# A change to a kernel

A Trainium2 kernel in Tile for eight cores. Each change is traced through the code before it is run; then its result is given, and at the end why.

## The inputs

From the reference program:

~~~python
D_MODEL = 1024
BATCH = 1
SEQ = 1024
DEPTH = 1
D_MIX = D_MODEL
A_HEADS = 8
A_HEAD_DIM = 64
D_A = A_HEADS * A_HEAD_DIM
B_GROUPS = 8
B_GROUP_DIM = 64
D_B = B_GROUPS * B_GROUP_DIM
D_IN = 2 * D_A + D_B
CHUNK = 128
N_EXPERTS = 64
TOP_K = 8
N_EXPERT_GROUPS = 8
TOPK_GROUPS = 4
D_EXPERT = 256
D_SHARED = 256
ROUTED_SCALE = 2.5
EXPERT_BLOCK = 128
EPS = 1e-6
kernel_name = "hybrid_sgu_fnet_moe_encoder"
_drawn_inputs = setup_float32
def setup_float32(seed: int = 0) -> dict:
    key = jax.random.key(0)
    ks = jax.random.split(key, 22)
    f32 = jnp.float32
    L = DEPTH
    def nrm(k, shape, scale):
        return jax.random.normal(k, shape, f32) * scale
    return {
        "x": jax.random.normal(ks[0], (BATCH, SEQ, D_MODEL), f32),
        "norm1_g": 1.0 + nrm(ks[1], (L, D_MODEL), 0.01),
        "w_in": nrm(ks[2], (L, D_MODEL, D_IN), D_MODEL ** -0.5),
        "sgu_ln_g": 1.0 + nrm(ks[3], (L, D_A), 0.01),
        "sgu_ln_b": nrm(ks[4], (L, D_A), 0.02),
        "w_spatial": nrm(ks[5], (L, A_HEADS, CHUNK, CHUNK), CHUNK ** -0.5),
        "b_spatial": 1.0 + nrm(ks[6], (L, A_HEADS, CHUNK), 0.01),
        "out_norm_a_g": 1.0 + nrm(ks[7], (L, D_A), 0.01),
        "out_norm_b_g": 1.0 + nrm(ks[8], (L, D_B), 0.01),
        "w_out": nrm(ks[9], (L, D_MIX, D_MODEL), D_MIX ** -0.5),
        "norm2_g": 1.0 + nrm(ks[10], (L, D_MODEL), 0.01),
        "w_router": nrm(ks[11], (L, D_MODEL, N_EXPERTS), D_MODEL ** -0.5),
        "router_bias": nrm(ks[12], (L, N_EXPERTS), 0.01),
        "w_gate": nrm(ks[13], (L, N_EXPERTS, D_MODEL, D_EXPERT), D_MODEL ** -0.5),
        "w_up": nrm(ks[14], (L, N_EXPERTS, D_MODEL, D_EXPERT), D_MODEL ** -0.5),
        "w_down": nrm(ks[15], (L, N_EXPERTS, D_EXPERT, D_MODEL), D_EXPERT ** -0.5),
        "ws_gate": nrm(ks[16], (L, D_MODEL, D_SHARED), D_MODEL ** -0.5),
        "ws_up": nrm(ks[17], (L, D_MODEL, D_SHARED), D_MODEL ** -0.5),
        "ws_down": nrm(ks[18], (L, D_SHARED, D_MODEL), D_SHARED ** -0.5),
        "final_norm_g": 1.0 + nrm(ks[19], (D_MODEL,), 0.01),
    }
def setup_float32(seed=0):
    import zlib
    import numpy as np
    out = dict(_drawn_inputs(seed))
    spreads = {}
    factors = {}
    for name, (base, spread) in spreads.items():
        noise = np.random.default_rng([zlib.crc32(name.encode()), seed]).standard_normal(out[name].shape)
        drawn = base * np.exp(spread * noise) if base else spread * noise
        out[name] = __import__('jax').numpy.asarray(drawn.astype(out[name].dtype))
    for name, factor in factors.items():
        out[name] = (out[name] * factor).astype(out[name].dtype)
    return out
def setup_inputs():
    return {k: jnp.asarray(v).astype(jnp.bfloat16) for k, v in setup_float32(0).items()}
~~~

## The kernel

This version passes the check below.

~~~python
import ml_dtypes
import numpy as np
from concourse import bass, mybir
from concourse.libnrt import PhysicalAddress, get_dma_mask_from_physical, logical_to_physical_core_id
BF = mybir.dt.bfloat16
F16 = mybir.dt.float16
F32 = mybir.dt.float32
I32 = mybir.dt.int32
U32 = mybir.dt.uint32
OP = mybir.AluOpType
AF = mybir.ActivationFunctionType
AX = mybir.AxisListType
ALL = ("core_a", "core_b", "hbm")
G8 = [list(range(8))]
EPS = 1e-6
NB = 2
HC = 128
CAP = NB * HC
CC = HC // 16
def input_shard_spec():
    return {
        "x": (None, ALL, None),
        "w_gate": (None, ALL, None, None),
        "w_up": (None, ALL, None, None),
        "w_down": (None, ALL, None, None),
    }
def _tables():
    bf = ml_dtypes.bfloat16
    k = np.arange(1024)
    ang = 2 * np.pi * ((k[:, None] * k[None, :]) % 1024) / 1024.0
    C, S = np.cos(ang) / 16.0, np.sin(ang) / 16.0
    dft = np.zeros((8, 128, 8, 256), np.float32)
    for c in range(8):
        for t in range(8):
            dft[c, :, t, 0:128] = C[t * 128:(t + 1) * 128, c * 128:(c + 1) * 128]
            dft[c, :, t, 128:256] = S[t * 128:(t + 1) * 128, c * 128:(c + 1) * 128]
    d = np.arange(64)
    a64 = 2 * np.pi * ((d[:, None] * d[None, :]) % 64) / 64.0
    cd = np.kron(np.eye(2), np.cos(a64)) / 16.0
    sd = -np.kron(np.eye(2), np.sin(a64)) / 16.0
    i = np.arange(128)
    ident = np.eye(128)
    upper = (i[:, None] < i[None, :]).astype(np.float32)
    ones = np.ones((128, 128))
    rep = (i[:, None] % 16 == i[None, :] % 16).astype(np.float32)
    cst = np.concatenate([ident, cd, sd, upper, ones, rep], axis=1).astype(np.float16)
    sel = np.zeros((8, 512), np.float32)
    for h in range(8):
        sel[h, h * 64:(h + 1) * 64] = 1
    fc = np.zeros((128, 128), np.float32)
    fc[:, 0:16] = np.arange(16)[None, :]
    tri = (np.arange(8)[None, :] < np.arange(8)[:, None]).astype(np.float32)
    fc[:, 16:80] = tri.reshape(1, 64)
    fc[:, 80:88] = i[:, None] + 128 * np.arange(8)[None, :] + 1
    fc[:, 88:96] = (i[:, None] // 16 == np.arange(8)[None, :])
    fc[:, 96] = 1025 + i
    fc[:, 97] = 1153 + i
    fc[:, 98:114] = np.arange(16)[None, :] - 256
    return dft.astype(np.float16), cst, sel.astype(bf), fc
def kernel(tc, ins, outs):
    nc = tc.nc
    dft_np, cst_np, sel_np, fc_np = _tables()
    dft_d = nc.inline_tensor(dft_np, name="dft_tab")
    cst_d = nc.inline_tensor(cst_np, name="cst_tab")
    sel_d = nc.inline_tensor(sel_np, name="sel_tab")
    fc_d = nc.inline_tensor(fc_np, name="fc_tab")
    part = nc.dram_tensor("part", [1280, 1024], BF)
    dall = nc.dram_tensor("dall", [8, 128, 1024], F16)
    pid = nc.sync.partition_id()
    V, S, T, P, SY = nc.vector, nc.scalar, nc.tensor, nc.gpsimd, nc.sync
    with tc.sbuf_pool(name="sb", bufs=1) as sb, tc.sbuf_pool(name="rot", bufs=2) as rot, \
            tc.psum_pool(name="p1", bufs=4) as p1, tc.psum_pool(name="p2", bufs=2) as p2:
        def b1(shape, dtype=F32, name="b1"):
            return p1.tile(shape, dtype, tag="b1", name=name)
        def b2(shape, dtype=F32, name="b2"):
            return p2.tile(shape, dtype, tag="b2", name=name)
        def st(shape, dtype, name):
            return sb.tile(shape, dtype, name=name)
        ph1 = tc.sbuf_pool(name="ph1", bufs=1)
        ph1p = ph1.__enter__()
        def st1(shape, dtype, name):
            return ph1p.tile(shape, dtype, name=name)
        def expert_tiles(e, pool):
            res = []
            for lst, nm, src, shp in ((wg, "wg", "w_gate", [128, 8, 256]), (wu, "wu", "w_up", [128, 8, 256]),
                                      (wd, "wd", "w_down", [128, 2, 1024])):
                t = pool.tile(shp, BF, name="%s%d" % (nm, e))
                lst.append(t)
                res.append((t, src, e))
            return res
        def load_part(p, after=None):
            big(p[0][:], ins[p[1]][0, p[2]].rearrange("(k p) n -> p k n", p=128), after)
        def load_expert(e, pool, after=None):
            for p in expert_tiles(e, pool):
                load_part(p, after)
        e2w, scat, last_y = [], [], [None]
        paced, depth = [], [3]
        def big(out, in_, after=None):
            d = SY.dma_start(out=out, in_=in_)
            if after is not None:
                tc.add_manual_dep(d.ins, after.ins.name,
                                  mybir.DependencyInfo(mybir.DependencyClass.Sync, mybir.DependencyReason.DATA),
                                  reason="let the exchange go first")
            if len(paced) >= depth[0]:
                tc.add_manual_dep(d.ins, paced[-depth[0]].ins.name,
                                  mybir.DependencyInfo(mybir.DependencyClass.Sync, mybir.DependencyReason.DATA),
                                  reason="pace the loads")
            paced.append(d)
        x = st([128, 1024], BF, "x")
        SY.dma_start(out=x[:], in_=ins["x"][0])
        cst = st([128, 768], F16, "cst")
        S.dma_start(out=cst[:], in_=cst_d[:, :])
        vec = st1([24, 128], BF, "vec")
        S.dma_start(out=vec[0:8, :], in_=ins["norm1_g"][0].rearrange("(k p) -> k p", p=128))
        warm = st([128, 1], F32, "warm")
        V.memset(warm[:], 0.25)
        S.activation(warm[:], warm[:], AF.Gelu)
        zero = st([128, 1024], BF, "zero")
        V.memset(zero[:], 0.0)
        wtile = zero[:, 0:512]
        def warm_pe(n):
            pwm = b1([128, 512])
            for i in range(n):
                T.matmul(pwm[:], lhsT=wtile[:, 0:128], rhs=wtile, start=(i == 0), stop=(i == n - 1))
        warm_pe(14)
        win = st1([128, 8, 1536], BF, "win")
        win_v = ins["w_in"][0].rearrange("(k p) n -> p k n", p=128)
        def load_win(c0):
            for k0 in (0, 4):
                big(win[:, k0:k0 + 4, c0:c0 + 512], win_v[:, k0:k0 + 4, c0:c0 + 512])
        load_win(1024)
        SY.dma_start(out=vec[8:16, :], in_=ins["norm2_g"][0].rearrange("(k p) -> k p", p=128))
        SY.dma_start(out=vec[16:20, :], in_=ins["out_norm_a_g"][0].rearrange("(k p) -> k p", p=128))
        SY.dma_start(out=vec[20:24, :], in_=ins["out_norm_b_g"][0].rearrange("(k p) -> k p", p=128))
        load_win(512)
        rows = st1([1, 3072], BF, "rows")
        SY.dma_start(out=rows[:, 2048:2560], in_=ins["sgu_ln_g"][0:1, :])
        SY.dma_start(out=rows[:, 2560:3072], in_=ins["sgu_ln_b"][0:1, :])
        wsp = st1([128, 8, 128], BF, "wsp")
        SY.dma_start(out=wsp[:], in_=ins["w_spatial"][0].rearrange("h (a b) q -> (h a) b q", b=8))
        sel = st1([8, 512], BF, "sel")
        SY.dma_start(out=sel[:], in_=sel_d[:, :])
        bsp = st1([8, 128], BF, "bsp")
        SY.dma_start(out=bsp[:], in_=ins["b_spatial"][0])
        dft = st1([128, 8, 256], F16, "dft")
        big(dft[:], dft_d[bass.ds(pid, 1)].rearrange("o p t f -> (o p) t f"))
        big(win[:, 0:4, 0:512], win_v[:, 0:4, 0:512])
        wout = st1([128, 8, 1024], BF, "wout")
        wr = st([128, 8, 64], BF, "wr")
        rb = st([128, 64], BF, "rb")
        fc = st([128, 128], F32, "fc")
        wsgu = st([128, 8, 512], BF, "wsgu")
        wsd = st([128, 2, 1024], BF, "wsd")
        wg, wu, wd = [], [], []
        def load_shared(after):
            big(wsgu[:, :, 0:256], ins["ws_gate"][0].rearrange("(k p) n -> p k n", p=128), after)
            big(wsgu[:, :, 256:512], ins["ws_up"][0].rearrange("(k p) n -> p k n", p=128), after)
            big(wsd[:], ins["ws_down"][0].rearrange("(k p) n -> p k n", p=128), after)
        def load_rest(after):
            big(win[:, 4:8, 0:512], win_v[:, 4:8, 0:512], after)
            SY.dma_start(out=rows[:, 0:1024], in_=ins["norm2_g"][0:1, :])
            SY.dma_start(out=rows[:, 1024:2048], in_=ins["final_norm_g"][:].unsqueeze(0))
            wout_v = ins["w_out"][0].rearrange("(k p) n -> p k n", p=128)
            for k0 in (0, 2, 4, 6):
                big(wout[:, k0:k0 + 2, :], wout_v[:, k0:k0 + 2, :])
            SY.dma_start(out=wr[:], in_=ins["w_router"][0].rearrange("(k p) n -> p k n", p=128))
            SY.dma_start(out=rb[:], in_=ins["router_bias"][0].partition_broadcast(128))
            SY.dma_start(out=fc[:], in_=fc_d[:, :])
            for e in range(2):
                load_expert(e, sb)
            e2w.extend(expert_tiles(2, sb))
            load_part(e2w[0])
        gub = [[st([128, CAP], F32, "gu%d%d" % (i, j)) for j in range(2)] for i in range(2)]
        for i in range(2):
            for j in range(2):
                P.memset(gub[i][j][:], 0.0)
        ident = cst[:, 0:128]
        cdm, sdm = cst[:, 128:256], cst[:, 256:384]
        upper, ones, repm = cst[:, 384:512], cst[:, 512:640], cst[:, 640:768]
        identf = st([128, 128], F32, "identf")
        P.tensor_copy(identf[:], ident)
        wrf = st([128, 8, 64], F32, "wrf")
        identb = st([128, 128], BF, "identb")
        V.tensor_copy(identb[:], ident)
        pv = b1([128, 8], BF)
        T.transpose(pv[:], vec[0:8, :], identb[0:8, 0:8])
        gcol = st([128, 24], F32, "gcol")
        g1t = st([128, 8], F32, "g1t")
        V.tensor_copy(g1t[:], pv[:])
        g1c, g2c, gac, gbc = g1t[:], gcol[:, 8:16], gcol[:, 16:20], gcol[:, 20:24]
        mhalf_t = st([128, 1], F32, "mhalf")
        P.memset(mhalf_t[:], -0.5)
        mhalf = mhalf_t[:]
        def rstd_of(ss, n, name):
            r = st([128, 1], F32, name)
            V.tensor_scalar(r[:], ss, 1.0 / n, EPS, OP.mult, OP.add)
            P.tensor_tensor(r[:], r[:], mhalf, OP.pow)
            return r
        junk = st([128, 1024], BF, "junk")
        ss1 = st([128, 1], F32, "ss1")
        S.activation(junk[:], x[:], AF.Square, accum_out=ss1[:])
        r1 = rstd_of(ss1[:], 1024, "r1")
        xs = st1([128, 1024], F16, "xs")
        S.activation(xs[:, 0:512], x[:, 0:512], AF.Copy, scale=r1[:])
        V.tensor_scalar(xs[:, 512:1024], x[:, 512:1024], r1[:], None, OP.mult)
        px = b1([128, 8, 128], F16)
        for k in range(8):
            T.transpose(px[:, k, :], xs[:, k * 128:(k + 1) * 128], ident)
        xT = st1([128, 8, 128], F16, "xT")
        for k0 in (0, 4):
            V.tensor_tensor(xT[:, k0:k0 + 4, :], px[:, k0:k0 + 4, :],
                            g1c[:, k0:k0 + 4].unsqueeze(2).to_broadcast([128, 4, 128]), OP.mult)
        def proj(c0):
            ps = b1([128, 512])
            for k in range(8):
                T.matmul(ps[:], lhsT=xT[:, k, :], rhs=win[:, k, c0:c0 + 512], start=(k == 0), stop=(k == 7))
            return ps
        pz = proj(1024)
        zb = st1([128, 512], F16, "zb")
        S.copy(zb[:, 0:256], pz[:, 0:256])
        zcopy = V.tensor_copy(zb[:, 256:512], pz[:, 256:512])
        load_rest(zcopy)
        zall = st1([128, 8, 512], F16, "zall")
        with tc.collective(replica_groups=G8, shared_outs=[zall[:]], sems=1) as cc:
            (rs,) = cc.sems
            n = cc.remote_dma_broadcast_einops(zall[:], zb[:], remote_sem=rs, repeat="R p f -> S p R f")
            cc.wait_inc(rs, n, acquire=[zall[:]])
        g2r = st([128, 1024], BF, "g2r")
        fg = st([128, 1024], BF, "fg")
        lng = st1([128, 512], BF, "lng")
        lnb = st1([128, 512], BF, "lnb")
        oner = st1([1, 128], BF, "oner")
        V.memset(oner[:], 1.0)
        def row_bcast(i):
            dst = (lng[:], lnb[:], g2r[:, 0:512], g2r[:, 512:1024], fg[:, 0:512], fg[:, 512:1024])[i]
            c0 = (2048, 2560, 0, 512, 1024, 1536)[i]
            pr0 = b1([128, 512])
            T.matmul(pr0[:], lhsT=oner[:], rhs=rows[:, c0:c0 + 512], start=True, stop=True)
            S.copy(dst, pr0[:])
        row_bcast(0)
        row_bcast(1)
        pvv = proj(512)
        v = st1([128, 512], F32, "v")
        S.activation(v[:], pvv[:], AF.Gelu)
        wst = st1([128, 8, 128], BF, "wst")
        pw = b1([128, 8, 128], BF)
        for h_ in range(8):
            T.transpose(pw[:, h_, :], wsp[:, h_, :], identb[:])
        V.tensor_copy(wst[:].rearrange("q h (a b) -> q b h a", b=8), pw[:].rearrange("q b (h a) -> q b h a", h=8))
        pv2 = b1([128, 24], BF)
        T.transpose(pv2[:], vec[:], identb[0:24, 0:24])
        V.tensor_copy(gcol[:], pv2[:])
        bst = st([128, 6], F32, "bst")
        V.bn_stats(bst[:], v[:])
        mv = st([128, 2], F32, "mv")
        V.bn_aggr(mv[:], bst[:])
        rv = st([128, 1], F32, "rv")
        V.tensor_scalar(rv[:], mv[:, 1:2], EPS, None, OP.add)
        P.tensor_tensor(rv[:], rv[:], mhalf, OP.pow)
        vn = st1([128, 512], F32, "vn")
        V.scalar_tensor_tensor(vn[:], v[:], mv[:, 0:1], lng[:], OP.subtract, OP.mult)
        vl = st1([128, 512], F16, "vl")
        V.scalar_tensor_tensor(vl[:], vn[:], rv[:], lnb[:], OP.mult, OP.add)
        ab = st1([128, 4, 256], F16, "ab")
        for j2 in range(2):
            pab = b1([128, 2, 256])
            for jj in range(2):
                j = j2 * 2 + jj
                for t in range(8):
                    T.matmul(pab[:, jj, :], lhsT=zall[:, t, j * 128:(j + 1) * 128], rhs=dft[:, t, :],
                             start=(t == 0), stop=(t == 7))
            if j2 == 0:
                V.tensor_copy(ab[:, 0:2, :], pab[:])
            else:
                S.copy(ab[:, 2:4, :], pab[:])
        pu = proj(0)
        u = st1([128, 512], F16, "u")
        S.activation(u[:], pu[:], AF.Gelu)
        pm = b1([128, 512])
        T.matmul(pm[:], lhsT=bsp[:], rhs=sel[:], start=True, stop=False)
        for h_ in range(8):
            T.matmul(pm[:, h_ * 64:(h_ + 1) * 64], lhsT=wst[:, h_, :], rhs=vl[:, h_ * 64:(h_ + 1) * 64],
                     start=False, stop=(h_ == 7))
        ya = st1([128, 512], F16, "ya")
        V.tensor_tensor(ya[:], pm[:], u[:], OP.mult)
        pya = b1([128, 4, 128], F16)
        for j in range(4):
            T.transpose(pya[:, j, :], ya[:, j * 128:(j + 1) * 128], ident)
        yaT = st1([128, 4, 128], F16, "yaT")
        V.tensor_tensor(yaT[:], pya[:], gac.unsqueeze(2).to_broadcast([128, 4, 128]), OP.mult)
        pyb = b1([128, 4, 128])
        T.matmul(pyb[:], lhsT=cdm, rhs=ab[:, :, 0:128], start=True, stop=False)
        T.matmul(pyb[:], lhsT=sdm, rhs=ab[:, :, 128:256], start=False, stop=True)
        ybT = st1([128, 4, 128], F16, "ybT")
        V.tensor_tensor(ybT[:], pyb[:], gbc.unsqueeze(2).to_broadcast([128, 4, 128]), OP.mult)
        sqb = st1([128, 4, 128], BF, "sqb")
        S.activation(sqb[:], pyb[:], AF.Square)
        ssa = st([128, 1], F32, "ssa")
        S.activation(junk[:, 0:512], ya[:], AF.Square, accum_out=ssa[:])
        ra = rstd_of(ssa[:], 512, "ra")
        h = st([128, 1024], F32, "h")
        po = b2([128, 1024])
        for hf in range(2):
            for j in range(4):
                T.matmul(po[:, hf * 512:(hf + 1) * 512], lhsT=yaT[:, j, :],
                         rhs=wout[:, j, hf * 512:(hf + 1) * 512], start=(j == 0), stop=(j == 3))
            sl = slice(hf * 512, (hf + 1) * 512)
            V.scalar_tensor_tensor(h[:, sl], po[:, sl], ra[:], x[:, sl], OP.mult, OP.add)
        pss = b1([128, 1])
        for j in range(4):
            T.matmul(pss[:], lhsT=sqb[:, j, :], rhs=ones[:, 0:1], start=(j == 0), stop=(j == 3))
        rbn = rstd_of(pss[:], 512, "rbn")
        po2 = b2([128, 1024])
        for hf in range(2):
            for j in range(4):
                T.matmul(po2[:, hf * 512:(hf + 1) * 512], lhsT=ybT[:, j, :],
                         rhs=wout[:, 4 + j, hf * 512:(hf + 1) * 512], start=(j == 0), stop=(j == 3))
        ss2 = st([128, 2], F32, "ss2")
        for hf in range(2):
            sl = slice(hf * 512, (hf + 1) * 512)
            V.scalar_tensor_tensor(h[:, sl], po2[:, sl], rbn[:], h[:, sl], OP.mult, OP.add)
            S.activation(junk[:, sl], h[:, sl], AF.Square, accum_out=ss2[:, hf:hf + 1])
        S.activation(warm[:], ss2[:, 1:2], AF.Sigmoid)
        for i in range(2, 6):
            row_bcast(i)
        P.tensor_copy(wrf[:], wr[:])
        ss2t = st([128, 1], F32, "ss2t")
        V.tensor_tensor(ss2t[:], ss2[:, 0:1], ss2[:, 1:2], OP.add)
        r2 = rstd_of(ss2t[:], 1024, "r2")
        ph1.__exit__(None, None, None)
        ph3 = tc.sbuf_pool(name="ph3", bufs=1)
        fall = ph3.__enter__().tile([128, 8, 1024], BF, name="fall")
        xrp_cm = tc.sbuf_pool(name="xrp", bufs=8)
        xrp = xrp_cm.__enter__()
        ph2 = tc.sbuf_pool(name="ph2", bufs=1)
        ph2p = ph2.__enter__()
        hn16 = st([128, 1024], F16, "hn16")
        for hf in range(2):
            sl = slice(hf * 512, (hf + 1) * 512)
            V.scalar_tensor_tensor(hn16[:, sl], h[:, sl], r2[:], g2r[:, sl], OP.mult, OP.mult)
        gall = st([128, 8, 8], F32, "gall")
        cc_cm = tc.collective(replica_groups=G8, shared_outs=[dall[:], gall[:]], sems=2)
        cc = cc_cm.__enter__()
        s0, s1 = cc.sems
        n0 = cc.remote_dma_broadcast_einops(dall[:].rearrange("r p f -> p r f"), hn16[:],
                                            remote_sem=s0, repeat="R p f -> S p R f")
        hnf = st([128, 8, 128], F32, "hnf")
        hnT = st([128, 8, 128], BF, "hnT")
        for hf in range(2):
            ph = b1([128, 4, 128])
            for j in range(4):
                k = hf * 4 + j
                T.transpose(ph[:, j, :], h[:, k * 128:(k + 1) * 128], identf[:])
            V.tensor_tensor(hnf[:, hf * 4:hf * 4 + 4, :], ph[:],
                            g2c[:, hf * 4:hf * 4 + 4].unsqueeze(2).to_broadcast([128, 4, 128]), OP.mult)
        plg = b1([128, 64])
        for k in range(8):
            T.matmul(plg[:], lhsT=hnf[:, k, :], rhs=wrf[:, k, :], start=(k == 0), stop=(k == 7))
        sc = st([128, 8, 8], F32, "sc")
        S.activation(sc[:].rearrange("p g e -> p (g e)"), plg[:], AF.Sigmoid, scale=r2[:])
        S.activation(warm[:], sc[:, 0, 0:1], AF.Silu)
        bi = st([128, 8, 8], F32, "bi")
        V.tensor_tensor(bi[:].rearrange("p g e -> p (g e)"), sc[:].rearrange("p g e -> p (g e)"), rb[:], OP.add)
        m8 = st([128, 8, 8], F32, "m8")
        for g in range(8):
            V.max(m8[:, g, :], bi[:, g, :])
        gs = st([128, 8], F32, "gs")
        V.tensor_tensor(gs[:], m8[:, :, 0], m8[:, :, 1], OP.add)
        t4 = st([128, 8], F32, "t4")
        V.max(t4[:], gs[:])
        V.memset(t4[:, 4:8], 3e38)
        rg = st([128, 8], F32, "rg")
        V.match_replace(rg[:], t4[:], gs[:], -3e38)
        V.tensor_scalar(rg[:], rg[:], -2e38, -1e30, OP.is_ge, OP.mult)
        mk = st([128, 8, 8], F32, "mk")
        V.tensor_tensor(mk[:], bi[:], rg[:].unsqueeze(2).to_broadcast([128, 8, 8]), OP.add)
        t8 = st([128, 8], F32, "t8")
        V.max(t8[:], mk[:])
        rep = st([128, 8, 8], F32, "rep")
        V.match_replace(rep[:], t8[:], mk[:], -3e38)
        wt = st([128, 64], F32, "wt")
        wsum = st([128, 1], F32, "wsum")
        V.scalar_tensor_tensor(wt[:], rep[:].rearrange("p g e -> p (g e)"), -2e38,
                               sc[:].rearrange("p g e -> p (g e)"), OP.is_lt, OP.mult, accum_out=wsum[:])
        V.reciprocal(wsum[:], wsum[:])
        gates = st([128, 64], F32, "gates")
        gates_i = V.tensor_scalar(gates[:], wt[:], wsum[:], 2.5, OP.mult, OP.mult)
        n1 = cc.remote_dma_broadcast_einops(gall[:], gates[:], remote_sem=s1,
                                            rearrange="R p (S e) -> S p R e")
        cc.wait_inc(s0, n0, acquire=[dall[:]])
        cc.wait_inc(s1, n1, acquire=[gall[:]])
        cc_cm.__exit__(None, None, None)
        part_v = part[:, :].rearrange("(t p) f -> p t f", p=128)
        depth[0] = 2
        load_part(e2w[1], gates_i)
        load_part(e2w[2], gates_i)
        for t0 in (0, 2, 4, 6, 8):
            big(part_v[:, t0:t0 + 2, :], zero[:].unsqueeze(1).to_broadcast([128, 2, 1024]), gates_i)
        load_expert(3, ph2p)
        msk = st([128, 8, 8], BF, "msk")
        V.tensor_scalar(msk[:], gall[:], 0.0, None, OP.is_gt)
        ppos = b1([128, 8, 8])
        T.matmul(ppos[:], lhsT=upper, rhs=msk[:], start=True, stop=False)
        for t in (0, 1, 2, 4, 5, 6):
            end = 4 if t < 4 else 8
            T.matmul(ppos[:, t + 1:end, :], lhsT=ones,
                     rhs=msk[:, t, :].unsqueeze(1).to_broadcast([128, end - t - 1, 8]),
                     start=False, stop=(t == 6))
        pcnt = b1([1, NB, 8])
        for t in range(8):
            T.matmul(pcnt[:, t // 4, :], lhsT=ones[:, 0:1], rhs=msk[:, t, :], start=(t % 4 == 0), stop=(t % 4 == 3))
        cnt = st([1, 8], I32, "cnt")
        cntf = st([1, 8], I32, "cntf")
        V.tensor_reduce(cntf[:], pcnt[:].rearrange("p b e -> p e b"), AX.X, OP.max)
        most = st([1, 1], I32, "most")
        V.tensor_reduce(most[:], pcnt[:].rearrange("p b e -> p (b e)"), AX.X, OP.max)
        V.tensor_scalar(cnt[:], cntf[:], 1, HC, OP.max, OP.min)
        posi = st([128, 8, 8], I32, "posi")
        V.scalar_tensor_tensor(posi[:], msk[:], -4096.0, ppos[:], OP.mult, OP.add)
        pr = st([128, 8, 8], I32, "pr")
        pq = st([128, 8, 8], I32, "pq")
        V.tensor_scalar(pq[:], posi[:], 4, None, OP.arith_shift_right)
        V.tensor_scalar(pr[:], posi[:], 15, None, OP.bitwise_and)
        oa = st([128, 8, 8, 16], F16, "oa")
        oq = st([128, 8, 8, CC], F16, "oq")
        ob = st([128, 8, 8, 2, CC], F16, "ob")
        io = fc[:, 0:16]
        io2 = fc[:, 98:98 + CC]
        dm = fc[:, 88:96]
        xm = st([128, NB, 8, 2 * CC], F16, "xm")
        gsl = st([128, NB, 8], F32, "gsl")
        vsl = st([128, NB, 8], F32, "vsl")
        sidx = st([128, NB, 8], U32, "sidx")
        tmp = st([128, NB * 8, 2, CC], F32, "tmp")
        gidx = st([128, NB, 8], U32, "gidx")
        emp = st([128, NB, 8], F32, "emp")
        def dispatch(rnd):
            pqr = pq
            if rnd:
                V.tensor_scalar(pqx[:], pq[:], CC * rnd, None, OP.subtract)
                pqr = pqx
            for t0 in (0, 4):
                ts = slice(t0, t0 + 4)
                bc = [128, 4, 8, 16]
                bq = [128, 4, 8, CC]
                V.tensor_tensor(oq[:, ts, :, :], pqr[:, ts, :].unsqueeze(3).to_broadcast(bq),
                                io2.unsqueeze(1).unsqueeze(1).to_broadcast(bq), OP.is_equal)
                P.tensor_tensor(ob[:, ts, :, 1, :], oq[:, ts, :, :],
                                gall[:, ts, :].unsqueeze(3).to_broadcast(bq), OP.mult)
                V.tensor_tensor(oa[:, ts, :, :], pr[:, ts, :].unsqueeze(3).to_broadcast(bc),
                                io.unsqueeze(1).unsqueeze(1).to_broadcast(bc), OP.is_equal)
                for t in range(t0, t0 + 4):
                    S.activation(ob[:, t, :, 0, :], oq[:, t, :, :], AF.Copy, scale=fc[:, 80 + t:81 + t])
            px0 = b1([128, NB, 8, 2 * CC])
            for t in range(8):
                T.matmul(px0[:, t // 4], lhsT=oa[:, t, :, :].rearrange("p e r -> p (e r)"),
                         rhs=ob[:, t, :, :, :].rearrange("p e a c -> p (e a c)"), start=(t % 4 == 0),
                         stop=(t % 4 == 3))
            V.tensor_tensor(xm[:], px0[:], dm.unsqueeze(1).unsqueeze(3).to_broadcast([128, NB, 8, 2 * CC]), OP.mult)
            pidx = b1([128, NB * 8, 2, CC])
            T.matmul(pidx[:], lhsT=repm, rhs=xm[:], start=True, stop=True)
            V.tensor_tensor(tmp[:], pidx[:],
                            dm.unsqueeze(1).unsqueeze(1).to_broadcast([128, NB * 8, 2, CC]), OP.mult)
            V.tensor_reduce(vsl[:].rearrange("p b e -> p (b e)"), tmp[:, :, 0, :], AX.X, OP.add)
            V.tensor_scalar(gidx[:], vsl[:], -1.0, 0.0, OP.add, OP.max)
            V.tensor_reduce(gsl[:].rearrange("p b e -> p (b e)"), tmp[:, :, 1, :], AX.X, OP.add)
            for b in range(NB):
                V.tensor_scalar(emp[:, b, :], vsl[:, b, :], 0.0, fc[:, 96 + b:97 + b], OP.is_equal, OP.mult)
            V.scalar_tensor_tensor(sidx[:], vsl[:], -1.0, emp[:], OP.add, OP.add)
        pqx = st([128, 8, 8], I32, "pqx")
        dispatch(0)
        drows = dall[:].rearrange("r p f -> (r p) f")
        xrs, xgs, hTs, halves, last_g = {}, {}, {}, ([], []), []
        def gather(e, behind=None):
            for b in range(NB):
                xr = xrp.tile([128, 1024], F16, name="xr")
                g_i = P.indirect_dma_start(
                    out=xr[:], out_offset=None, in_=drows,
                    in_offset=bass.IndirectOffsetOnAxis(ap=gidx[:, b, e:e + 1], axis=0))
                if behind is not None:
                    tc.add_manual_dep(g_i.ins, behind.ins.name,
                                      mybir.DependencyInfo(mybir.DependencyClass.NoSync, mybir.DependencyReason.DATA),
                                      reason="the scatter goes first")
                last_g.append(g_i)
                xrs[e, b] = xr
        def turn(e):
            xg = rot.tile([128, 8, CAP], BF, name="xg")
            for b in range(NB):
                xr = xrs.pop((e, b))
                pt = b1([128, 8, 128], F16)
                for k in range(8):
                    T.transpose(pt[:, k, :], xr[:, k * 128:(k + 1) * 128], ident)
                (V.tensor_copy if b == 0 else S.copy)(xg[:, :, b * 128:(b + 1) * 128], pt[:])
            xgs[e] = xg
        def gate_up(e, dyn=True):
            xg = xgs.pop(e)
            hT = rot.tile([128, 2, CAP], BF, name="hT")
            def ts_(ap):
                return ap.shape_from_register(T.shape_register(e)) if dyn else ap
            def ss_(ap):
                return ap.shape_from_register(S.shape_register(e)) if dyn else ap
            for f in range(2):
                pgu = b1([128, 2, CAP])
                for i, w in enumerate((wg, wu)):
                    for k in range(8):
                        T.matmul(ts_(pgu[:, i, :]),
                                 lhsT=w[e][:, k, f * 128:(f + 1) * 128],
                                 rhs=ts_(xg[:, k, :]),
                                 start=(k == 0), stop=(k == 7))
                sgt, upt = gub[f]
                S.activation(ss_(sgt[:]), ss_(pgu[:, 0, :]), AF.Silu)
                S.activation(ss_(upt[:]), ss_(pgu[:, 1, :]), AF.Copy)
                V.tensor_tensor(hT[:, f, :], sgt[:], upt[:], OP.mult)
            hTs[e] = hT
        def down(e):
            hT = hTs.pop(e)
            for b in range(NB):
                pd = b2([128, 1024])
                for hf in range(2):
                    for f in range(2):
                        T.matmul(pd[:, hf * 512:(hf + 1) * 512], lhsT=hT[:, f, b * 128:(b + 1) * 128],
                                 rhs=wd[e][:, f, hf * 512:(hf + 1) * 512], start=(f == 0), stop=(f == 1))
                y = rot.tile([128, 1024], BF, name="y", bufs=4)
                S.activation(y[:, 0:512], pd[:, 0:512], AF.Copy, scale=gsl[:, b, e:e + 1])
                last_y[0] = V.tensor_scalar(y[:, 512:1024], pd[:, 512:1024], gsl[:, b, e:e + 1], None, OP.mult)
                sca = P.indirect_dma_start(out=part[:, :],
                                           out_offset=bass.IndirectOffsetOnAxis(ap=sidx[:, b, e:e + 1], axis=0),
                                           in_=y[:], in_offset=None, compute_op=OP.add)
                scat.append(sca)
                for other in halves[1 - b]:
                    tc.declare_no_dep(sca.ins, other, reason="the halves hold distinct tokens")
                halves[b].append(sca.ins)
        E = mybir.EngineType
        most_v = nc.values_load(most[0:1, 0:1], engines=[E.PE, E.Activation, E.DVE, E.Pool], min_val=0, max_val=512)
        _, counts = nc.values_load_multi_w_load_instructions(
            cnt[0:1, :], engines=[mybir.EngineType.PE, mybir.EngineType.Activation], min_val=1, max_val=HC,
            skip_runtime_bounds_check_because="clamped to 1..HC when written")
        for e in range(8):
            for eng in (T, S):
                eng.move_shape([eng.shape_register(e)], [((1, counts[e]), (HC, NB))])
        for e in range(4):
            gather(e)
        for e in range(4, 8):
            load_expert(e, ph2p, after=last_g[1])
        warm_pe(18)
        turn(0)
        for e in range(8):
            gate_up(e)
            if e + 1 < 8:
                turn(e + 1)
            down(e)
            if e < 4:
                gather(e + 4, scat[-1])
            if e == 4:
                load_shared(scat[-1])
            if e == 0:
                for i in range(8):
                    P.memset(fall[:, i, :], 0.0)
        with tc.If(most_v > HC):
            _, full = nc.values_load_multi_w_load_instructions(
                cntf[0:1, :], engines=[E.PE, E.Activation, E.DVE, E.Pool], min_val=0, max_val=512)
            for rnd in range(1, 512 // HC):
                with tc.If(most_v > HC * rnd):
                    dispatch(rnd)
                    for e in range(8):
                        with tc.If(full[e] > HC * rnd):
                            gather(e)
                            turn(e)
                            gate_up(e, dyn=False)
                            down(e)
        ph2.__exit__(None, None, None)
        tail = tc.sbuf_pool(name="tail", bufs=1)
        tailp = tail.__enter__()
        cuts = (slice(0, 512), slice(512, 768), slice(768, 1024))
        rcv = [tailp.tile([128, 8, c.stop - c.start], BF, name="rcv%d" % i) for i, c in enumerate(cuts)]
        part_s = part[0:1024, :].rearrange("(s p) f -> p s f", p=128)
        with tc.collective(replica_groups=G8, shared_outs=[t[:] for t in rcv], sems=3) as cc:
            for i, c in enumerate(cuts):
                n = cc.remote_dma_broadcast_einops(rcv[i][:], part_s[:, :, c],
                                                   remote_sem=cc.sems[i], rearrange="R p S f -> S p R f")
            for i in range(3):
                cc.wait_inc(cc.sems[i], n, acquire=[rcv[i][:]])
        hnt_i = S.copy(hnT[:], hnf[:])
        tc.add_manual_dep(hnt_i.ins, last_y[0].ins.name,
                          mybir.DependencyInfo(mybir.DependencyClass.Sync, mybir.DependencyReason.DATA),
                          reason="the routed experts first")
        pg = b1([128, 512])
        for k in range(8):
            T.matmul(pg[:], lhsT=hnT[:, k, :], rhs=wsgu[:, k, :], start=(k == 0), stop=(k == 7))
        sg = st([128, 256], F32, "sg")
        S.activation(sg[:], pg[:, 0:256], AF.Silu, scale=r2[:])
        sh = st([128, 256], BF, "sh")
        V.scalar_tensor_tensor(sh[:], pg[:, 256:512], r2[:], sg[:], OP.mult, OP.mult)
        psh = b1([128, 2, 128], BF)
        for f in range(2):
            T.transpose(psh[:, f, :], sh[:, f * 128:(f + 1) * 128], identb[:])
        shT = st([128, 2, 128], BF, "shT")
        V.tensor_copy(shT[:], psh[:])
        ssf = st([128, 3], F32, "ssf")
        pcs = [b1([128, c.stop - c.start]) for c in cuts]
        for i, c in enumerate(cuts):
            T.matmul(pcs[i][:], lhsT=identf[:], rhs=h[:, c], start=True, stop=False)
            for f in range(2):
                T.matmul(pcs[i][:], lhsT=shT[:, f, :], rhs=wsd[:, f, c], start=False, stop=False)
        pwm = b2([128, 512])
        for i in range(14):
            T.matmul(pwm[:], lhsT=wtile[:, 0:128], rhs=wtile, start=(i == 0), stop=(i == 13))
        sst = st([128, 2], F32, "sst")
        for i, c in enumerate(cuts):
            for r in range(8):
                T.matmul(pcs[i][:], lhsT=ident, rhs=rcv[i][:, r, :], start=False, stop=(r == 7))
            S.activation(junk[:, c], pcs[i][:], AF.Square, accum_out=ssf[:, i:i + 1])
            if i == 0:
                V.tensor_scalar(sst[:, 0:1], ssf[:, 0:1], 1.0 / 1024, EPS, OP.mult, OP.add)
            else:
                V.scalar_tensor_tensor(sst[:, (i % 2):(i % 2) + 1], ssf[:, i:i + 1], 1.0 / 1024,
                                       sst[:, 1 - (i % 2):2 - (i % 2)], OP.mult, OP.add)
        rf = sst[:, 0:1]
        P.tensor_tensor(rf, rf, mhalf, OP.pow)
        fin = st([128, 1024], BF, "fin")
        outc = [slice(q * 256, (q + 1) * 256) for q in range(4)]
        for c, src in zip(outc, (pcs[0][:, 0:256], pcs[0][:, 256:512], pcs[1][:], pcs[2][:])):
            V.scalar_tensor_tensor(fin[:, c], src, rf, fg[:, c], OP.mult, OP.mult)
        out_v = outs[0][0].rearrange("(r p) f -> p r f", p=128)
        with tc.collective(replica_groups=G8, shared_outs=[fall[:]], sems=4) as cc:
            for arm in tc.SwitchCoreId([mybir.EngineType.Pool], n=128):
                r = arm.logical % 8
                base = arm.logical - r
                phys = [logical_to_physical_core_id(base + q, arm.node_id_4) for q in range(8)]
                mask = [get_dma_mask_from_physical(p_, phys[0]) for p_ in phys]
                dst = PhysicalAddress.from_phys(phys[0], node_id=arm.node_id_4)
                for q, c in enumerate(outc):
                    cc.remote_dma(fall[:, r, c], fin[:, c], remote_sem=cc.sems[q], pid=dst.pnc,
                                  routing_id=dst.rid, dma_engine_mask=mask[r])
                if r == 0:
                    for q, c in enumerate(outc):
                        cc.wait_inc(cc.sems[q], sum(bin(m).count("1") for m in mask), acquire=[fall[:, :, c]])
        for c in outc:
            SY.dma_start(out=out_v[:, :, c], in_=fall[:, :, c])
        tail.__exit__(None, None, None)
        xrp_cm.__exit__(None, None, None)
        ph3.__exit__(None, None, None)
~~~

## The check

Each version is built for the chip and then run in the instruction-level simulator with its race detector on. The run must end, and the outputs must be finite and agree with the reference within bounds. A version can fail by a data race, a semaphore race, a deadlock, NaN or inf, wrong values, a read of memory that it has not written, or a refusal by the build. The simulator fills memory that was never written with NaN and refuses most reads of bytes that still belong to an earlier tile. Tile gives a tile its slot at its first write; tiles of one tag take their slots in the order in which the code first writes them, while other ready work may be reordered; a deadlock over slots is found when the kernel is built.

## Change 1, to the kernel above

~~~diff
--- before.py
+++ after.py
@@ -65,7 +65,7 @@
     sel_d = nc.inline_tensor(sel_np, name="sel_tab")
     fc_d = nc.inline_tensor(fc_np, name="fc_tab")
     part = nc.dram_tensor("part", [1280, 1024], BF)
-    dall = nc.dram_tensor("dall", [8, 128, 1024], F16)
+    dall = nc.dram_tensor("dall", [8, 128, 1024], BF)
     pid = nc.sync.partition_id()
     V, S, T, P, SY = nc.vector, nc.scalar, nc.tensor, nc.gpsimd, nc.sync
     with tc.sbuf_pool(name="sb", bufs=1) as sb, tc.sbuf_pool(name="rot", bufs=2) as rot, \
@@ -334,7 +334,7 @@
         xrp = xrp_cm.__enter__()
         ph2 = tc.sbuf_pool(name="ph2", bufs=1)
         ph2p = ph2.__enter__()
-        hn16 = st([128, 1024], F16, "hn16")
+        hn16 = st([128, 1024], BF, "hn16")
         for hf in range(2):
             sl = slice(hf * 512, (hf + 1) * 512)
             V.scalar_tensor_tensor(hn16[:, sl], h[:, sl], r2[:], g2r[:, sl], OP.mult, OP.mult)
@@ -473,7 +473,7 @@
         xrs, xgs, hTs, halves, last_g = {}, {}, {}, ([], []), []
         def gather(e, behind=None):
             for b in range(NB):
-                xr = xrp.tile([128, 1024], F16, name="xr")
+                xr = xrp.tile([128, 1024], BF, name="xr")
                 g_i = P.indirect_dma_start(
                     out=xr[:], out_offset=None, in_=drows,
                     in_offset=bass.IndirectOffsetOnAxis(ap=gidx[:, b, e:e + 1], axis=0))
@@ -483,14 +483,18 @@
                                       reason="the scatter goes first")
                 last_g.append(g_i)
                 xrs[e, b] = xr
-        def turn(e):
+        def turn(e, dyn=True):
             xg = rot.tile([128, 8, CAP], BF, name="xg")
+            def ts_(ap):
+                return ap.shape_from_register(T.shape_register(8 + e)) if dyn else ap
             for b in range(NB):
                 xr = xrs.pop((e, b))
-                pt = b1([128, 8, 128], F16)
+                pt = b1([128, 8, 128], BF)
                 for k in range(8):
-                    T.transpose(pt[:, k, :], xr[:, k * 128:(k + 1) * 128], ident)
-                (V.tensor_copy if b == 0 else S.copy)(xg[:, :, b * 128:(b + 1) * 128], pt[:])
+                    T.matmul(ts_(pt[:, k, :]), lhsT=xr[:, k * 128:(k + 1) * 128], rhs=ts_(identb[:]),
+                             start=True, stop=True, is_transpose=True)
+                V.tensor_copy(xg[:, 0:4, b * 128:(b + 1) * 128], pt[:, 0:4, :])
+                S.copy(xg[:, 4:8, b * 128:(b + 1) * 128], pt[:, 4:8, :])
             xgs[e] = xg
         def gate_up(e, dyn=True):
             xg = xgs.pop(e)
@@ -538,6 +542,7 @@
         for e in range(8):
             for eng in (T, S):
                 eng.move_shape([eng.shape_register(e)], [((1, counts[e]), (HC, NB))])
+            T.move_shape([T.shape_register(8 + e)], [((1, counts[e]),)])
         for e in range(4):
             gather(e)
         for e in range(4, 8):
@@ -565,7 +570,7 @@
                     for e in range(8):
                         with tc.If(full[e] > HC * rnd):
                             gather(e)
-                            turn(e)
+                            turn(e, dyn=False)
                             gate_up(e, dyn=False)
                             down(e)
         ph2.__exit__(None, None, None)
~~~

### Trace

1. The hunks in order.
   - `dall` goes from F16 to BF, still [8,128,1024].
   - `hn16` goes from F16 to BF, the source of the broadcast.
   - `xr` (pool xrp) goes from F16 to BF.
   - `turn` gains `dyn`. `pt` (tag b1) becomes BF. `T.transpose` becomes `T.matmul(..., is_transpose=True)` with `identb`, and its output and moving operand are shaped by register `8 + e`. The copy to `xg` is split by k between Vector and Scalar.
   - A `T.move_shape` fills register `8 + e` with `((1, counts[e]),)`.
   - The overflow rounds call `turn(e, dyn=False)`.

2. Exchange dtype. `hn16` is written by two `scalar_tensor_tensor` calls from F32 `h`, then broadcast into `dall`. Both are BF, so the bytes per row stay 2048. Nothing else names `dall` except `drows` and the acquire list. `gather` reads `drows` into `xr`, BF to BF, so no cast is asked of the DMA. Sizes are unchanged, so xrp keeps 2 KiB per slot. Does precision suffer? `xg` was BF before, so the expert input was already rounded to BF there; only the place of the rounding moves. This closes.

3. Operands of the transpose. `lhsT=xr[:, k*128:(k+1)*128]` is [128 tokens, 128 features]; `rhs=identb[:]` has tokens on partitions; the output is features by columns. The Trainium skill's TensorE page gives `out = in.T @ identity`, with data and identity in these places. All three are BF, so the transpose writes the input dtype. `identb` is written by `V.tensor_copy(identb[:], ident)` near the start, in pool `sb`, and stays alive. The operands are legal as far as the printed lines go.

4. The register. `move_shape([T.shape_register(8 + e)], [((1, counts[e]),)])` gives one free dimension, step 1, count `counts[e]`. `pt[:, k, :]` and `identb[:]` each have one free dimension, so the form matches. `counts` comes from `cnt`, clamped to 1..128, and is loaded for PE. Register indices run from 8 to 15 next to 0 to 7. How many exist is not printed, so nothing is concluded from that.

5. What the shaped transpose writes, by hand. Take `counts[e]` = n. For each k, columns 0 to n-1 of `pt[:, k, :]` are written, which is 2n bytes of a 256-byte run. The skill's PSUM page states that an odd count also zeroes the half-word after the last element, so n = 71 covers 72 columns. For k = 0 the written bytes are 0..143; for k = 1, 256..399; for k = 7, 1792..1935. The next k starts at a multiple of 256, so no padding spills into it.

6. Is n ever below 128? There are 1024 tokens with 8 experts each, 8192 selections over 64 experts, so the mean is 128 per expert and 64 per half of 512 tokens. `cntf` is the larger of the two halves. Each half has 4096 selections. For `cnt` to be 128 at every expert, each would need 128 in one half, using all 8192 selections with none left in the other half. Random x does not do that. So n is well under 128 for most experts, on any schedule.

7. What the copies read. `V.tensor_copy(xg[:, 0:4, b * 128:(b + 1) * 128], pt[:, 0:4, :])` and `S.copy(xg[:, 4:8, ...], pt[:, 4:8, :])` carry no register shape. They read all 128 columns of each k. With n = 71, columns 72 to 127 (bytes 144..255 of each run) are read without any write under this `pt`.

8. Who owns those bytes? Tag b1 has four slots of one bank. The last tiles before the first `turn(0)` are, in order: two `ph`, `plg`, `ppos`, `pcnt`, `px0`, `pidx`, `pwm` of `warm_pe(18)`, then `pt` for b = 0. Taking slots round robin, `pt` gets the slot of `pcnt`, and of the first `ph` before it. `ph` is [128,4,128] F32, which fills the whole 2 KiB. The remaining bytes therefore hold `ph` data. Another free slot would likewise hold an earlier tile's bytes. Does anything clear the slot? No memset of `pt` exists in `turn`.

9. Does a consumer make this harmless in value? `gate_up` with `dyn=True` reads `ts_(xg[:, k, :])`, shaped `((1, counts[e]), (HC, NB))`: n columns of each half. The garbage columns of `xg` are not multiplied. `gub` was zeroed once and later keeps finite leftovers, weighted by `gsl` = 0 in empty slots. So the final numbers would not change. The check, however, refuses the read itself, and the read is in the two copies, before `gate_up`. A middle trip (e = 4) has slots with an earlier tile's bytes beneath; the last (e = 7) is alike.

10. The split copy. Vector and Scalar read the same bank of `pt`. The PSUM page says two reads in one bank and quadrant collide. Tile serializes any same-bank pair of two engines within a tensor, so they are ordered. The previous code's `pz` was also read by both engines under that tracking. This closes.

11. Accumulation bits. Each transpose has start and stop set and never accumulates, so clearing the bank's bits for k = 1 does not disturb the data of k = 0. This closes.

12. The overflow rounds. `dyn=False` gives a full 128 columns to `pt` and `gate_up` alike, with `full[e]` guarding the call. No partial read arises there.

13. Weighing. The dtype hunks, the operands and the two-engine copy hold. The fault is the unshaped copy of a `pt` whose columns from n upward were not written in its lifetime, and it is met at a `turn` whose count leaves a gap, probably `turn(0)`. It does not depend on schedule. NaN is less likely as the first sign. The remaining chance of passing lies in how the ownership check credits a register-shaped write: if it credited the full static shape, that check would not refuse the read. The forecast is a refused read of another tile's data.

Verdict before the run: it reads memory that it has not written, or goes out of bounds (chance of passing: 20 in 100).

### Result

The version read memory that it had not written, or went out of bounds.

~~~text
concourse.bass_interp.WorkerFailure: Worker process crashed during simulation: 1 (exit code 1), 2 (exit code 1), 3 (exit code 1), 4 (exit code 1), 5 (exit code 1), 6 (exit code 1), 7 (exit code 1), 8 (exit code 1)
Worker 1 raised RuntimeError: Attempt to read data for psum tensor b1_837 (id: 31) accessed memory that's potentially conflicting with
- b1_416 (line 74, id: 21)
(The other workers' errors are in this exception's `raised`, and on stderr.)
~~~

## Trying a fix

Step 7 found this fault. `b1_837` (id 31) is likely a `pt`, read past its written columns by the unshaped copies; `b1_416` (line 74, id 21) is the earlier tag b1 tile whose bytes remain there. Every dynamic `turn` needs copies shaped like its writes.

~~~diff
--- before.py
+++ after.py
@@ -488,12 +488,16 @@
             def ts_(ap):
                 return ap.shape_from_register(T.shape_register(8 + e)) if dyn else ap
-            for b in range(NB):
-                xr = xrs.pop((e, b))
-                pt = b1([128, 8, 128], BF)
-                for k in range(8):
-                    T.matmul(ts_(pt[:, k, :]), lhsT=xr[:, k * 128:(k + 1) * 128], rhs=ts_(identb[:]),
-                             start=True, stop=True, is_transpose=True)
-                V.tensor_copy(xg[:, 0:4, b * 128:(b + 1) * 128], pt[:, 0:4, :])
-                S.copy(xg[:, 4:8, b * 128:(b + 1) * 128], pt[:, 4:8, :])
+            def ss_(ap):
+                return ap.shape_from_register(S.shape_register(e)) if dyn else ap
+            xr2 = [xrs.pop((e, b)) for b in range(NB)]
+            for k0 in (0, 4):
+                pt = b1([128, 4, CAP], BF)
+                for b in range(NB):
+                    for j in range(4):
+                        k = k0 + j
+                        T.matmul(ts_(pt[:, j, b * 128:(b + 1) * 128]), lhsT=xr2[b][:, k * 128:(k + 1) * 128],
+                                 rhs=ts_(identb[:]), start=True, stop=True, is_transpose=True)
+                for j in range(4):
+                    S.activation(ss_(xg[:, k0 + j, :]), ss_(pt[:, j, :]), AF.Copy)
             xgs[e] = xg
         def gate_up(e, dyn=True):
~~~

Each `pt` now holds four k for both halves, still 2 KiB, so one copy per k uses the existing Scalar register e: counts[e] columns at step 128, twice. It reads exactly what the transposes wrote, and `gate_up` reads the same columns of `xg`. Vector has no loaded counts, so its share goes to Scalar. The risks are a shaped bf16 PSUM read being treated otherwise than the F32 one, or a later fault that this refusal hid. Chance of passing: 80 in 100.

The patched version passed the check.

The run confirms that shaped copies from `pt` close the refused read, and that register `e` also serves a bf16 source in PSUM; the patched version was not run on a chip. The patch cures the fault. It gives up the change's split of the copies between Vector and Scalar, in the overflow rounds too, and the first copies now wait for both gathered halves.

## Why change 1 failed

Where an earlier tile used the slot, columns of a PSUM tile that no write has covered since it took the slot still belong to that earlier tile, and the simulator refuses a read of them. That rule comes with the check. Before the change, `T.transpose` wrote all 128 columns, so the full copies were covered.

On a chip the stale columns would only reach columns of `xg` that `gate_up`, shaped by register `e`, never multiplies. By the code only the checker objects.

The trace in hindsight. Step 7 decided it. Step 8 is loose: its list of earlier tiles supports only a guess at the slot's previous owner, since slots need not rotate strictly. Step 6 rested on a mean of 64 per half, which is sound for random x but no printed count. Step 13's doubt, whether the checker credits a register-shaped write with its full static shape, is settled: it does not. Step 4 left open how many shape registers exist; the patched version passes with indices 8 to 15 on TensorE, so they were no obstacle. Step 2 is wrong in a detail: besides `drows` and the acquire list, the broadcast's destination and `shared_outs=[dall[:], gall[:]]` also name `dall`, which does not change its conclusion.

To carry over. When a write to a tile is narrowed to a register-held count, check that every reader of that tile, on each engine, is narrowed to at most the same count, or that whatever else it reads is written first.
